# A change to a kernel

A Trainium2 kernel in raw Bass. Each change is traced through the code before it is run; then its result is given, and at the end why.

## The inputs

From the reference program:

~~~python
D_MODEL = 1024
BATCH = 1
SEQ = 128
DEPTH = 1
DEC_BATCH = 1
DEC_SEQ = 1024
PAST_LEN = 256
GRID_W = 64
MIX_WIDTH = D_MODEL
HG_WIDTH = MIX_WIDTH // 2
HG_HEAD_DIM = 128
HG_HEADS = HG_WIDTH // HG_HEAD_DIM
ATT_WIDTH = MIX_WIDTH - HG_WIDTH
HEAD_DIM = 64
N_HEADS = ATT_WIDTH // HEAD_DIM
N_KV_HEADS = 2
KV_WIDTH = N_KV_HEADS * HEAD_DIM
IN_WIDTH = 5 * HG_WIDTH + ATT_WIDTH + 2 * KV_WIDTH
D_FF = 128 * ((8 * D_MODEL // 3 + 127) // 128)
CHUNK = 16
Q_BLOCK = 128
ROPE_THETA = 10000.0
N_MOD = 9
ALPHA = (2.0 * DEPTH) ** 0.25
BETA = (8.0 * DEPTH) ** -0.25
LN_EPS = 1e-6
RMS_EPS = 1e-6
f32 = jnp.float32
kernel_name = "hymba_hgrn2_gqa_macaron_deepnorm_prefix_dit_step"
_drawn_inputs = setup_inputs
def setup_inputs(seed: int = 0) -> dict:
    key = jax.random.key(seed)
    ks = jax.random.split(key, 24)
    nrm = lambda k, shape, scale: scale * jax.random.normal(k, shape, f32)
    d = D_MODEL
    col_scale = jnp.ones((IN_WIDTH,), f32)
    col_scale = col_scale.at[HG_WIDTH:2 * HG_WIDTH].set(BETA).at[IN_WIDTH - KV_WIDTH:].set(BETA)
    return {
        "x_prompt": nrm(ks[0], (BATCH, SEQ, d), 1.0),
        "x_sample": nrm(ks[1], (DEC_BATCH, DEC_SEQ, d), 1.0),
        "cache_k": nrm(ks[2], (DEC_BATCH, DEPTH, PAST_LEN, N_KV_HEADS, HEAD_DIM), 1.0),
        "cache_v": nrm(ks[3], (DEC_BATCH, DEPTH, PAST_LEN, N_KV_HEADS, HEAD_DIM), 0.5),
        "state_hgrn_fwd": nrm(ks[4], (DEC_BATCH, DEPTH, HG_HEADS, HG_HEAD_DIM, HG_HEAD_DIM), 0.5),
        "state_hgrn_bwd": nrm(ks[5], (DEC_BATCH, DEPTH, HG_HEADS, HG_HEAD_DIM, HG_HEAD_DIM), 0.5),
        "c": nrm(ks[6], (DEC_BATCH, d), 1.0),
        "c_ctx": nrm(ks[7], (d,), 1.0),
        "w_mod": nrm(ks[8], (DEPTH, d, N_MOD * d), 0.5 * d ** -0.5),
        "b_mod": nrm(ks[9], (DEPTH, N_MOD * d), 0.02),
        "w_ffn1_in": nrm(ks[10], (DEPTH, d, 2 * D_FF), BETA * d ** -0.5),
        "w_ffn1_out": nrm(ks[11], (DEPTH, D_FF, d), BETA * D_FF ** -0.5),
        "w_ffn2_in": nrm(ks[12], (DEPTH, d, 2 * D_FF), BETA * d ** -0.5),
        "w_ffn2_out": nrm(ks[13], (DEPTH, D_FF, d), BETA * D_FF ** -0.5),
        "w_in": nrm(ks[14], (DEPTH, d, IN_WIDTH), d ** -0.5) * col_scale,
        "w_out": nrm(ks[15], (DEPTH, MIX_WIDTH, d), BETA * MIX_WIDTH ** -0.5),
        "q_norm_g": 1.0 + nrm(ks[16], (DEPTH, HEAD_DIM), 0.05),
        "k_norm_g": 1.0 + nrm(ks[17], (DEPTH, HEAD_DIM), 0.05),
        "hg_norm_g": 1.0 + nrm(ks[18], (DEPTH, HG_WIDTH), 0.05),
        "lb_logits_fwd": nrm(ks[19], (DEPTH + 1, HG_WIDTH), 0.5),
        "lb_logits_bwd": nrm(ks[20], (DEPTH + 1, HG_WIDTH), 0.5),
        "ln_g": 1.0 + nrm(ks[21], (DEPTH, 3, d), 0.05),
        "ln_b": nrm(ks[22], (DEPTH, 3, d), 0.02),
    }
def setup_inputs(seed=0):
    import zlib
    import numpy as np
    out = dict(_drawn_inputs(seed))
    spreads = {}
    factors = {'cache_k': 8.0,
     'cache_v': 8.0,
     'state_hgrn_fwd': 8.0,
     'state_hgrn_bwd': 8.0,
     'w_ffn1_in': 3.286,
     'w_ffn1_out': 3.288,
     'w_ffn2_in': 3.384,
     'w_ffn2_out': 3.376,
     'q_norm_g': 8.0,
     'hg_norm_g': 8.0}
    for name, (base, spread) in spreads.items():
        noise = np.random.default_rng([zlib.crc32(name.encode()), seed]).standard_normal(out[name].shape)
        drawn = base * np.exp(spread * noise) if base else spread * noise
        out[name] = __import__('jax').numpy.asarray(drawn.astype(out[name].dtype))
    for name, factor in factors.items():
        out[name] = (out[name] * factor).astype(out[name].dtype)
    return out
~~~

## The kernel

This version passes the check below. Parts that the changes do not touch are left out, as marked.

~~~python
from contextlib import ExitStack
import numpy as np
import concourse.bass as bass
from concourse import mybir
ALU = mybir.AluOpType
ACT = mybir.ActivationFunctionType
F32 = mybir.dt.float32
F16 = mybir.dt.float16
F32R = mybir.dt.float32r
I32 = mybir.dt.int32
AX_X = mybir.AxisListType.X
P = 128
D = 1024
# ... lines 14 to 16 left out
NT = TOK // P
CTX_T = N_LAT // P
CH = 384
NCH = TOK // CH
TPC = CH // P
FF = 2816
NB = FF // P
GB = 2
NG = NB // GB
# ... lines 26 to 44 left out
class Plan:
    def __init__(self, nc, base):
        self.nc, self.at = nc, base
    def __call__(self, name, shape, dt=F32):
        size = int(np.prod(shape[1:])) * (2 if dt == F16 else 4)
        t = self.nc.alloc_sbuf_tensor_at(name, shape, dt, offset=self.at)
        self.at += (size + 31) // 32 * 32
        assert self.at <= self.nc.sbuf_usable_end, (name, self.at, self.nc.sbuf_usable_end)
        return t
class Chain:
    def __init__(self, eng, sem):
        self.eng, self.sem, self.n = eng, sem, 0
    def __call__(self, ins):
        self.n += 1
        ins.then_inc(self.sem, 1)
        self.eng.wait_ge(self.sem, self.n)
class LoopChain(Chain):
    def begin(self, i, per, before=0):
        self.per, self.n, self.base = per, 0, i * per + before
    def __call__(self, ins):
        self.n += 1
        ins.then_inc(self.sem, 1)
        self.eng.wait_ge(self.sem, self.base + self.n)
    def end(self):
        assert self.n == self.per, self.n
def power_of_two(nc, link, bound, q, s):
    link(nc.vector.tensor_scalar(q.bitcast(I32), bound.bitcast(I32), EXPONENT, None, ALU.bitwise_and))
    link(nc.vector.tensor_scalar(q, q, TINY, FULL, ALU.max, ALU.mult))
    link(nc.vector.reciprocal(s, q))
def spread_max(nc, K, out, column):
    return nc.tensor.matmul(out, column.broadcast_to([P, P]), K.ident[:], start=True, stop=True)
def largest(nc, out, x):
    return nc.vector.tensor_reduce(out, x, AX_X, ALU.max, apply_absolute_value=True)
class Feed:
    def __init__(self, K, ctx, nc, tag, src, tmp, banks, scale_i, shift_i):
        self.K, self.nc, self.src, self.tmp, self.banks = K, nc, src, tmp, banks
        self.scale_i, self.shift_i = scale_i, shift_i
        sem = lambda n: K.semaphore(f"{tag}_{n}")
        self.turned, self.affine, self.hi, self.lo = sem("turned"), sem("affine"), sem("feed_hi"), sem("feed_lo")
    def turn(self, pe, wait_chunk):
        for c in range(NCH):
            wait_chunk(c)
            for k in range(KT):
                n = c * KT + k
                if n >= 4:
                    pe.wait_ge(self.affine, n - 3)
                for j in range(TPC):
                    t = c * TPC + j
                    last = self.nc.tensor.transpose(self.banks[n % 4][:, j * P:(j + 1) * P],
                                                    self.src[:, t, k * P:(k + 1) * P], self.K.ident[:])
                last.then_inc(self.turned, 1)
    def scale(self, act):
        K, nc = self.K, self.nc
        for c in range(NCH):
            for k in range(KT):
                n = c * KT + k
                act.wait_ge(self.turned, n + 1)
                if n >= 2:
                    act.wait_ge(self.lo, n - 1)
                cuts = [(0, CH, 0)] if c < NCH - 1 else [(0, CH - P, 0), (CH - P, CH, 1)]
                for a, b, v in cuts:
                    last = nc.scalar.activation(self.tmp[n % 2][:, a:b], self.banks[n % 4][:, a:b], ACT.Identity,
                                                bias=K.mod[:, self.shift_i * KT + k, v:v + 1],
                                                scale=K.mod[:, self.scale_i * KT + k, v:v + 1])
# ... lines 109 to 121 stand in the diff
        self.res_src, self.out_dst, self.gB, self.bB, self.xo = res_src, out_dst, gB, bB, xo
        sem = lambda n: K.semaphore(f"{tag}_{n}")
        self.gate = place(f"{tag}_gate_rows", [P, 2, D])
        self.xs = place(f"{tag}_residual", [P, D])
        self.st = place(f"{tag}_stats", [P, 2, 6])
        self.mv = place(f"{tag}_meanvar", [P, NT, 2])
        self.rs = place(f"{tag}_rstd", [P, NT])
        self.half = place(f"{tag}_minus_half", [P, 1])
        self.gates, self.rows = sem("gate_rows_loaded"), sem("ln_rows_loaded")
# ... lines 131 to 137 stand in the diff
                         .broadcast_to([P, D])).then_inc(self.gates, 16)
        sp.dma_start(self.xs[:], self.res_src(0)).then_inc(self.res, 16)
        affine_free()
        sp.dma_start(self.gB, K.ln_g[self.ln_i:self.ln_i + 1, :].broadcast_to([P, D])).then_inc(self.rows, 16)
        sp.dma_start(self.bB, K.ln_b[self.ln_i:self.ln_i + 1, :].broadcast_to([P, D])).then_inc(self.rows, 16)
        for t in range(1, NT + 2):
# ... lines 144 to 153 stand in the diff
        nc, v = self.nc, int(t == CTX_T)
        if t == 0:
            dve.wait_ge(self.gates, 32)
        if inv is None:
            ins = nc.vector.tensor_tensor(Y[:, t, :], Y[:, t, :] if src is None else src, self.gate[:, v, :], ALU.mult)
        else:
            ins = nc.vector.scalar_tensor_tensor(Y[:, t, :], src, inv, self.gate[:, v, :], ALU.mult, ALU.mult)
        if freed is not None:
            ins.then_inc(freed, 1)
            dve.wait_ge(freed, t + 1)
        else:
            self.link(ins)
        dve.wait_ge(self.res, 16 * (t + 1))
        nc.vector.scalar_tensor_tensor(Y[:, t, :], self.xs[:], ALPHA, Y[:, t, :], ALU.mult, ALU.add).then_inc(self.res_used, 1)
        dve.wait_ge(self.res_used, t + 1)
        if t:
            dve.wait_ge(self.bn, t)
        for h in range(2):
            self.link(nc.vector.bn_stats(self.st[:, h, :], Y[:, t, h * 512:(h + 1) * 512]))
        nc.vector.bn_aggr(self.mv[:, t, :], self.st[:]).then_inc(self.bn, 1)
    def unit(self, dve, t, Y):
        dve.wait_ge(self.bn, t + 1)
        dve.wait_ge(self.rstd, t + 1)
# ... lines 177 to 182 stand in the diff
            dve.wait_ge(self.stored, 16 * t)
        dve.wait_ge(self.z, t + 1)
        self.link(nc.vector.tensor_tensor(self.xo, Y[:, t, :], self.gB, ALU.mult))
        nc.vector.tensor_tensor(self.xo, self.xo, self.bB, ALU.add).then_inc(self.xo_done, 1)
    def pool(self, gp):
        nc = self.nc
        link = Chain(gp, self.pool_chain)
        link(nc.gpsimd.memset(self.half[:], -0.5))
        def rstd(t):
            gp.wait_ge(self.bn, t + 1)
            link(nc.gpsimd.tensor_scalar(self.rs[:, t:t + 1], self.mv[:, t, 1:2], EPS, None, ALU.add))
            nc.gpsimd.tensor_tensor(self.rs[:, t:t + 1], self.rs[:, t:t + 1], self.half[:], ALU.pow).then_inc(self.rstd, 1)
        for t in range(NT):
            rstd(t)
def modulation_phase(nc, K, place, banks):
    with ExitStack() as ctx:
        sem = lambda n: K.semaphore(f"mod_{n}")
        rows1 = place("param_rows_1", [P, P])
        rows2 = place("param_rows_2", [C_END - P, P])
        silu = place("silu_cond", [P, KT, 2])
        wbuf = [place(f"w_mod_{i}", [P, KT, D]) for i in range(2)]
        tmp = [place(f"mod_tmp_{i}", [P, CH]) for i in range(2)]
        bounce = place("mod_bounce", [P, 2, P])
        ncol = place("mod_scratch", [P, 16, 2])
        bounds = place("mod_bounds", [P, 8])
        feed = Feed(K, ctx, nc, "mod", K.Y, tmp, [banks[i] for i in range(4)], 1, 0)
        p_col, p_mod, p_spread = banks[4], banks[5], K.wide[3]
        rows_in, ident_ok, cols_t, cols_ok, silu_ok = (sem(n) for n in ("rows_in", "ident_ok", "cols_turned", "cols_ok", "silu_ok"))
        w_in = [sem("w_in_even"), sem("w_in_odd")]
        w_used, chain, mod_ok = (sem(n) for n in ("w_used", "chain", "mod_ok"))
        bound_ok, bound_in = sem("bounds_ready"), sem("bounds_spread")
        x_in, pool_chain, r_turned, r_ok, r_out = (sem(n) for n in ("x_in", "pool_chain", "rows_turned", "rows_ok", "rows_out"))
        w_mod = K.w_mod[0].rearrange("(k p) n -> p k n", p=P)
        block = ctx.enter_context(nc.Block())
        @block.sync
        def _(sp):
            vec = lambda a, n: a.rearrange("(j p) -> j p", p=P) if n else a
            sp.dma_start(rows1[C_BMOD:C_LNG, :], K.b_mod[0].rearrange("(j p) -> j p", p=P)).then_inc(rows_in, 16)
            sp.dma_start(rows1[C_LNG:C_LNB, :], K.ln_g.rearrange("l (j p) -> (l j) p", p=P)).then_inc(rows_in, 16)
            sp.dma_start(rows1[C_LNB:C_C, :], K.ln_b.rearrange("l (j p) -> (l j) p", p=P)).then_inc(rows_in, 16)
            sp.dma_start(rows1[C_C:C_CCTX, :], K.c[0].rearrange("(j p) -> j p", p=P)).then_inc(rows_in, 16)
            sp.dma_start(rows2[0:C_LBF - P, :], K.c_ctx.rearrange("(j p) -> j p", p=P)).then_inc(rows_in, 16)
            sp.dma_start(rows2[C_LBF - P:C_LBB - P, :], K.lb_f.rearrange("l (j p) -> (l j) p", p=P)).then_inc(rows_in, 16)
            sp.dma_start(rows2[C_LBB - P:C_HGN - P, :], K.lb_b.rearrange("l (j p) -> (l j) p", p=P)).then_inc(rows_in, 16)
            sp.dma_start(rows2[C_HGN - P:C_END - P, :], K.hg_g[0].rearrange("(j p) -> j p", p=P)).then_inc(rows_in, 16)
            for m in range(N_MOD):
                if m >= 2:
                    sp.wait_ge(w_used, m - 1)
                sp.dma_start(wbuf[m % 2][:], w_mod[:, :, m * D:(m + 1) * D]).then_inc(w_in[m % 2], 16)
                if m == 1:
                    for t in range(NT):
                        sp.dma_start(K.Y[:, t, :], K.x_rows(t)).then_inc(x_in, 16)
            for v in range(2):
                sp.wait_ge(r_ok, v + 1)
                sp.dma_start(K.mod_rows[v].rearrange("(j p) -> j p", p=P), bounce[0:72, v, :]).then_inc(r_out, 16)
            sp.wait_ge(r_out, 32)
        @block.gpsimd
        def _(gp):
            link = Chain(gp, pool_chain)
            link(nc.gpsimd.memset(K.ident[:], 0.0))
            nc.gpsimd.affine_select(out=K.ident[:], in_=K.ident[:], compare_op=ALU.not_equal, fill=1.0, base=0,
                                    pattern=[[-1, P]], channel_multiplier=1).then_inc(ident_ok, 1)
        @block.tensor
        def _(pe):
# ... lines 247 to 266 left out
            feed.turn(pe, lambda c: pe.wait_ge(x_in, 16 * NT) if c == 0 else None)
        @block.scalar
        def _(act):
# ... lines 270 to 276 left out
            feed.scale(act)
        @block.vector
        def _(dve):
# ... lines 280 to 286 left out
            link(largest(nc, bounds[:, 0:1], K.Y[:].rearrange("p t d -> p (t d)")))
# ... lines 288 to 327 left out
            for c in range(NCH):
                feed.rest(dve, c)
def ffn_phase(nc, K, place, banks, tag, w_in, w_out, res_src, out_dst, gate_i, ln_i, feed_i, unit_i):
    with ExitStack() as ctx:
        sem = lambda n: K.semaphore(f"{tag}_{n}")
        Y = K.Y
        win = [[place(f"{tag}_win_{s}_{x}", [P, 2, KT, P], F16) for x in ("hi", "lo")] for s in range(2)]
        raw_at = place.at
        wraw = [place(f"{tag}_win_raw_{s}", [P, 2, KT, P]) for s in range(2)]
        gB = nc.alloc_sbuf_tensor_at(f"{tag}_ln_g_rows", [P, D], F32, offset=raw_at)
        bB = nc.alloc_sbuf_tensor_at(f"{tag}_ln_b_rows", [P, D], F32, offset=raw_at + 4 * D)
        wout = [place(f"{tag}_wout_{x}", [P, GB, D], F16) for x in ("hi", "lo")]
        out_at = place.at
        oraw = [place(f"{tag}_wout_raw_{s}", [P, D]) for s in range(GB)]
        xo = nc.alloc_sbuf_tensor_at(f"{tag}_x_row", [P, D], F32, offset=out_at)
        hf = [place(f"{tag}_h_{x}", [P, GB, TOK]) for x in ("even", "odd")]
        h = [place(f"{tag}_h_{x}", [P, GB, TOK], F16) for x in ("hi", "lo")]
        sa = [place(f"{tag}_silu_{i}", [P, CH]) for i in range(2)]
        rmax, wmax, wq, ws, winv = (place(f"{tag}_win_{n}", [P, 2]) for n in ("row_max", "max", "unit", "scale", "inverse"))
        omax, oq, os_ = (place(f"{tag}_wout_{n}", [P, GB]) for n in ("max", "unit", "scale"))
        hmax = place(f"{tag}_h_max", [P, GB, NCH])
        hrow = place(f"{tag}_h_row_max", [P, GB])
        htop, hall, hq, hs = (place(f"{tag}_h_{n}", [P, 1]) for n in ("top", "all_max", "unit", "scale"))
        hfac = place(f"{tag}_h_factor", [P, GB])
        norm = Norm(K, ctx, nc, tag, place, ln_i, gate_i, res_src, out_dst, gB[:], bB[:], xo[:])
        feed = None
        if feed_i is not None:
            feed = Feed(K, ctx, nc, tag, Y, sa, banks[0:4], *feed_i)
        pa, pu, py = banks[0:2], banks[2:4], banks[4:7]
        h_all, w_all = banks[7][:, 0:P], [banks[7][:, P:2 * P], banks[7][:, 2 * P:3 * P]]
        raw_in = [sem("win_loaded_even"), sem("win_loaded_odd")]
        w_max, w_spread, w_scale, in_hi, in_lo = (sem(n) for n in ("win_max", "win_max_spread", "win_scaled", "win_hi", "win_lo"))
        out_in = [sem("wout_loaded_even"), sem("wout_loaded_odd")]
        o_scale, out_hi, out_lo = sem("wout_scaled"), sem("wout_hi"), sem("wout_lo")
        au, silu, hprod, h_hi, h_lo = sem("au_ready"), sem("silu_done"), sem("h_done"), sem("h_hi"), sem("h_lo")
        h_max, h_spread, h_scale = sem("h_max"), sem("h_max_spread"), sem("h_scaled")
        y_ready, y_added, chain = sem("y_ready"), sem("y_added"), sem("chain")
        wi_v = w_in[0].rearrange("(k p) (s n) -> p s k n", p=P, s=2)
        wo_v = w_out[0].rearrange("(b p) n -> p b n", p=P)
        block = ctx.enter_context(nc.Block())
        UPG = GB * NCH
        HPG = 2 * NT
        @block.sync
        def _(sp):
            def load_in(blk, par):
                for s in range(2):
                    sp.dma_start(wraw[par][:, s], wi_v[:, s, :, bass.ds(blk * P, P)]).then_inc(raw_in[par], 16)
            def load_out(blk, par):
                sp.dma_start(oraw[par][:], wo_v[:, bass.ds(blk, 1), :]).then_inc(out_in[par], 16)
            def group(i):
                sp.wait_ge(in_lo, i * GB + 2)
                load_in(i * GB + 3, 1)
                sp.wait_ge(in_lo, i * GB + 3)
                load_in(i * GB + 4, 0)
                sp.wait_ge(out_lo, i * GB + GB)
                for b in range(GB):
                    load_out(i * GB + (GB + b), b)
            load_in(0, 0)
            load_in(1, 1)
            for b in range(GB):
                load_out(b, b)
            sp.wait_ge(in_lo, 1)
            load_in(2, 0)
            group(0)
            with sp.Fori(1, NG - 2, 1) as i:
                group(i)
            sp.wait_ge(in_lo, NB - 2)
            load_in(NB - 1, 1)
# ... lines 396 to 402 stand in the diff
                blk = i * GB + b
                u = i * UPG + (b * NCH + c)
                if c == 0:
                    pe.wait_ge(in_lo, blk + 1)
                pe.wait_ge(hprod, u + 1)
                s = (b * NCH + c) % 2
                for half, bank in ((0, pa[s]), (1, pu[s])):
                    n = 0
                    for k in range(KT):
                        for w, a in PASSES:
                            last = nc.tensor.matmul(bank[:, 0:CH], win[b][w][:, half, k, :],
                                                    K.A[a][:, k, c * CH:(c + 1) * CH],
                                                    start=(n == 0), stop=(n == 3 * KT - 1))
                            n += 1
                last.then_inc(au, 1)
            def spread_win(blk, par):
                pe.wait_ge(w_max, blk + 1)
                pe.wait_ge(w_scale, blk)
                spread_max(nc, K, w_all[par], rmax[:, par:par + 1]).then_inc(w_spread, 1)
            def spread_h(i, last=False):
                pe.wait_ge(h_max, i + 1)
                pe.wait_ge(w_scale, i * GB + (GB if last else GB + 1))
                spread_max(nc, K, h_all, htop[:]).then_inc(h_spread, 1)
            def down(i):
                pe.wait_ge(out_lo, i * GB + GB)
                for t in range(NT):
                    pe.wait_ge(h_lo, i * UPG + GB * (t // TPC + 1))
                    for half in range(2):
                        m = 2 * t + half
                        pe.wait_ge(y_added, i * HPG + m + 1)
                        n = 0
                        for b in range(GB):
                            for a, w in PASSES:
                                last = nc.tensor.matmul(py[m % 3], h[a][:, b, t * P:(t + 1) * P],
                                                        wout[w][:, b, half * 512:(half + 1) * 512],
                                                        start=(n == 0), stop=(n == 3 * GB - 1))
                                n += 1
                        last.then_inc(y_ready, 1)
            def group(i, first=False, last=False):
                up(i, 0, 0)
                if not first:
                    spread_h(i - 1)
                spread_win(i * GB + 1, 1)
                up(i, 0, 1)
                up(i, 0, 2)
                if not last:
                    if not first:
                        pe.wait_ge(h_scale, i)
                    pe.wait_ge(w_scale, i * GB + 2)
                    spread_win(i * GB + 2, 0)
                if not first:
                    down(i - 1)
                for c in range(NCH):
                    up(i, 1, c)
            pe.wait_ge(w_max, 1)
            spread_max(nc, K, w_all[0], rmax[:, 0:1]).then_inc(w_spread, 1)
            group(0, first=True)
            with pe.Fori(1, NG - 1, 1) as i:
                group(i)
            group(NG - 1, last=True)
            spread_h(NG - 1, last=True)
            down(NG - 1)
            if feed:
                feed.turn(pe, lambda c: pe.wait_ge(norm.z, TPC * (c + 1)))
        @block.scalar
        def _(act):
# ... lines 469 to 508 left out
            if feed:
                feed.scale(act)
        @block.vector
        def _(dve):
# ... lines 513 to 525 left out
            def win_lo(blk, par):
                dve.wait_ge(in_hi, blk + 1)
                nc.vector.scalar_tensor_tensor(win[par][1][:], wraw[par][:], ws[:, par:par + 1], win[par][0][:],
                                               ALU.mult, ALU.subtract).then_inc(in_lo, 1)
# ... lines 530 to 563 left out
            def hidden_lo(i, par):
                for c in range(NCH):
                    for b in range(GB):
                        at = slice(c * CH, (c + 1) * CH)
                        dve.wait_ge(h_hi, i * UPG + (c * GB + b + 1))
                        nc.vector.scalar_tensor_tensor(h[1][:, b, at], hf[par][:, b, at], hfac[:, b:b + 1], h[0][:, b, at],
                                                       ALU.mult, ALU.subtract).then_inc(h_lo, 1)
            def add(i, t, fresh=False):
                for half in range(2):
                    m = 2 * t + half
                    dst = Y[:, t, half * 512:(half + 1) * 512]
                    dve.wait_ge(y_ready, i * HPG + m + 1)
                    if fresh:
                        ins = nc.vector.tensor_scalar(dst, py[m % 3], hq[:], None, ALU.mult)
                    else:
                        ins = nc.vector.scalar_tensor_tensor(dst, py[m % 3], hq[:], dst, ALU.mult, ALU.add)
                    ins.then_inc(y_added, 1)
            def group(i, par, n, first=False, fresh=False, last=False):
                if not last:
                    win_max(i * GB + 2, 0, n + 1)
                if not first:
                    dve.wait_ge(h_lo, i * UPG - UPG)
                product(i, par, 0, 0)
                if not first:
                    hidden_scale(i - 1)
                win_scale(i * GB + 1, 1)
                if not first:
                    hidden_lo(i - 1, 1 - par)
                win_lo(i * GB + 1, 1)
                product(i, par, 0, 1)
                product(i, par, 0, 2)
                if not last:
                    win_scale(i * GB + 2, 0)
                if not first:
                    if not fresh:
                        dve.wait_ge(y_added, (i - 1) * HPG + 3)
                    for t in range(NT):
                        add(i - 1, t, fresh)
                if not last:
                    win_lo(i * GB + 2, 0)
                wout_scale(i)
                product(i, par, 1, 0)
                wout_lo(i)
                product(i, par, 1, 1)
                if not last:
                    win_max(i * GB + 3, 1, n + 1)
                product(i, par, 1, 2)
                hidden_max(i)
            link.begin(0, 0)
            win_max(0, 0, 0)
            win_max(1, 1, 0)
            win_scale(0, 0)
            win_lo(0, 0)
            group(0, 0, 0, first=True)
            link.at = link.n
            per = 24
            link.begin(1, per, link.at - per)
            group(1, 1, 1, fresh=True)
            link.end()
            with dve.Fori(2, NG - 1, 2) as i:
                link.begin(i, per, link.at - per)
                group(i, 0, i)
                link.end()
                link.begin(i + 1, per, link.at - per)
                group(i + 1, 1, i + 1)
                link.end()
            link.begin(NG - 1, per, link.at - per)
            group(NG - 1, 0, NG - 1, last=True)
            hidden_scale(NG - 1, last=True)
            hidden_lo(NG - 1, 0)
            norm.start(dve)
            for t in range(NT + 1):
                if t < NT:
                    add(NG - 1, t)
                    dve.wait_ge(y_added, (NG - 1) * HPG + 2 * t + 5)
# ... lines 639 to 647 stand in the diff
def qkv_phase(nc, K, place, banks):
    NH10 = NH + NKV
    with ExitStack() as ctx:
        sem = lambda n: K.semaphore(f"qkv_{n}")
        W = 256
        pieces = [5 * HGW + m * W for m in range((QW + 2 * KVW) // W)]
        NP = len(pieces)
        wraw = [place(f"qkv_w_raw_{m}", [P, KT, W]) for m in range(2)]
        w = [[place(f"qkv_w_{s}_{x}", [P, KT, W], F16) for x in ("hi", "lo")] for s in range(2)]
        rmax, wmax, wq, ws, winv = (place(f"qkv_w_{n}", [P, NP]) for n in ("row_max", "max", "unit", "scale", "inverse"))
        p_spread = banks[4:7]
        sq = [place(f"qkv_square_{i}", [P, NH10 * DH]) for i in range(2)]
        ra, rb = place("qkv_rope_a", [P, NH10 * DH]), place("qkv_rope_b", [P, NH10 * DH])
        g = place("qk_norm_rows", [P, 2, DH])
        tab = place("rope_tables", [P, 2, NT, DH])
        ss = place("qkv_square_sums", [P, NT, NH10])
        half = place("qkv_minus_half", [P, NH10])
        raw_in = [sem("w_loaded_even"), sem("w_loaded_odd")]
        hi, lo, acc, left = sem("w_hi"), sem("w_lo"), sem("accumulated"), sem("left_psum")
        w_max, w_spread, w_scale = sem("w_max"), sem("w_max_spread"), sem("w_scaled")
        consts, squared, summed, rstd, roped, chain, pchain, cached = (
            sem(n) for n in ("consts", "squared", "summed", "rstd", "roped", "chain", "pool_chain", "cache_stored"))
        wv = K.w_mix[0].rearrange("(k p) n -> p k n", p=P)
        block = ctx.enter_context(nc.Block())
        @block.sync
        def _(sp):
            def load(m):
                col = pieces[m]
                sp.dma_start(wraw[m % 2][:], wv[:, :, col:col + W]).then_inc(raw_in[m % 2], 16)
            load(0)
            load(1)
            sp.dma_start(g[:, 0, :], K.q_g.broadcast_to([P, DH])).then_inc(consts, 16)
            sp.dma_start(g[:, 1, :], K.k_g.broadcast_to([P, DH])).then_inc(consts, 16)
            for i in range(2):
                sp.dma_start(tab[:, i], K.rope[i].rearrange("(t p) d -> p t d", p=P)).then_inc(consts, 16)
            sp.wait_ge(lo, 1)
            load(2)
            sp.wait_ge(left, 3 * NT)
            sp.dma_start(K.new_v, K.V[:, CTX_T, :]).then_inc(cached, 16)
            sp.wait_ge(roped, NT)
            sp.dma_start(K.new_k, K.QK[:, CTX_T, QW:]).then_inc(cached, 16)
            sp.wait_ge(cached, 32)
        @block.tensor
        def _(pe):
            def bounce(m):
                pe.wait_ge(w_max, m + 1)
                spread_max(nc, K, p_spread[m][:, 0:P], rmax[:, m:m + 1]).then_inc(w_spread, 1)
            bounce(0)
            bounce(1)
            for m in range(NP):
                pe.wait_ge(lo, m + 1)
                for t in range(NT):
                    u = m * NT + t
                    if (m, t) == (0, 4):
                        pe.wait_ge(w_scale, 2)
                        bounce(2)
                    if u >= 4:
                        pe.wait_ge(left, u - 3)
                    n = 0
                    for k in range(KT):
                        for a, x in PASSES:
                            last = nc.tensor.matmul(banks[u % 4][:, 0:W], K.A[a][:, k, t * P:(t + 1) * P],
                                                    w[m % 2][x][:, k, :], start=(n == 0), stop=(n == 3 * KT - 1))
# ... lines 711 to 786 left out
def attention_phase(nc, K, place, banks):
    HPK = NH // NKV
    with ExitStack() as ctx:
        sem = lambda n: K.semaphore(f"att_{n}")
# ... lines 791 to 799 left out
        assert spare.at <= K.o_at + 4 * HGH * TOK
# ... lines 801 to 852 left out
        def needs_queries(cur):
            return cur is not None and cur["kv"] == 0
# ... lines 855 to 1012 left out
def hgrn_phase(nc, K, place, banks):
    with ExitStack() as ctx:
        sem = lambda n: K.semaphore(f"scan_{n}")
# ... lines 1016 to 1043 left out
        stored, chain, pchain = sem("states_stored"), sem("chain"), sem("pool_chain")
# ... lines 1045 to 1064 left out
        def after(d, c):
            if c == (LSC - 1, 0)[d]:
                return None
            if c == (NSC - 1, LSC)[d]:
                return fin[d][:]
            return S[:, c + (1, -1)[d], :]
        block = ctx.enter_context(nc.Block())
        @block.sync
        def _(sp):
# ... lines 1074 to 1076 left out
            def final(h):
                for d, dst in enumerate((K.new_f, K.new_b)):
                    sp.dma_start(dst[bass.ds(h, 1)].rearrange("o k v -> (o k) v"), fin[d][:]).then_inc(stored, 16)
            def load(h, b):
                sp.dma_start(raw[:, b], wv[:, :, COLS[b] + h * P:COLS[b] + (h + 1) * P]).then_inc(raw_in, 16)
# ... lines 1082 to 1086 left out
            for b in range(NBLK):
                load(0, b)
            initial(0)
            spread_max(0)
            for b in range(NBLK):
                sp.wait_ge(w_lo, b + 2)
                load(1, b)
            spread_max(1)
            for h in range(HGH):
                if h + 2 < HGH:
                    for b in range(NBLK):
                        sp.wait_ge(w_lo, (h + 1) * NBLK + b + 2)
                        load(h + 2, b)
# ... lines 1100 to 1106 left out
            sp.wait_ge(stored, HGH * 32 + 32)
# ... lines 1108 to 1127 left out
        def _(pe):
# ... lines 1129 to 1154 left out
            def scan_round(h, d, r, nxt):
# ... lines 1156 to 1158 left out
                gaps = fill[3 * d + r] if nxt is not None else [(), (), ()]
# ... lines 1160 to 1200 left out
            def scan_head(h, nxt):
# ... lines 1202 to 1208 left out
                if nxt is not None:
# ... lines 1210 to 1218 left out
        def _(act):
# ... lines 1220 to 1269 left out
            def scan_head(h, nxt):
                some = lambda f, *a: f(nxt, *a) if nxt is not None else None
# ... lines 1272 to 1317 left out
        def _(dve):
            for s, credit in ((w_lo, 1), (am_s, 1), (st_s, 2), (o_s, 2), (oe_s, 1), (u_s, 1), (stored, 32), (v_ok, 1)):
# ... lines 1320 to 1394 left out
            def states(h, d, r, js):
                for j in js:
# ... lines 1397 to 1399 left out
                    for c in range(CPT) if d == 0 else range(CPT - 1, -1, -1):
                        n = t * CPT + c
                        if after(d, n) is not None:
                            link(nc.vector.scalar_tensor_tensor(after(d, n), before(d, n), sc[d][:, 1, n:n + 1],
                                                                ub[p % 2][:, c * P:(c + 1) * P], ALU.mult, ALU.add))
                    dve.sem_inc(st_s, 1)
            def norm(h):
# ... lines 1407 to 1415 left out
            def scan_head(h, nxt, more=False):
                some = lambda f, *a: f(nxt, *a) if nxt is not None else None
# ... lines 1418 to 1423 left out
                dve.wait_ge(stored, h * 32 + 32)
# ... lines 1425 to 1456 left out
                norm(h)
# ... lines 1458 to 1478 left out
def mix_out_phase(nc, K, place, banks):
    with ExitStack() as ctx:
        sem = lambda n: K.semaphore(f"mixout_{n}")
        Y = K.Y
# ... lines 1483 to 1487 left out
        gB, bB, xo = (place(f"mixout_{n}", [P, D]) for n in ("ln_g_rows", "ln_b_rows", "x_row"))
        norm = Norm(K, ctx, nc, "mixout", place, 1, 5, K.x1_rows, K.x2_rows, gB[:], bB[:], xo[:])
        feed = Feed(K, ctx, nc, "mixout", Y, tmp, banks[0:4], 7, 6)
        py = K.wide[2:4]
# ... lines 1492 to 1498 left out
        def _(sp):
            sp.dma_start(raw[:], wv).then_inc(raw_in, 16)
            norm.load(sp, lambda: None)
        @block.tensor
        def _(pe):
            pe.wait_ge(o_max, 1)
            spread_max(nc, K, banks[0][:, 0:P], otop[:]).then_inc(o_spread, 1)
            for t in range(NT):
                if t >= 2:
                    pe.wait_ge(y_taken, t - 1)
                n = 0
                for k in range(KT):
                    if t == 0:
                        pe.wait_ge(w_lo, k + 1)
                        pe.wait_ge(o_lo, k + 1)
                    for a, w in PASSES:
                        for half in range(2):
                            last = nc.tensor.matmul(py[t % 2][:, half * 512:(half + 1) * 512],
                                                    K.A[a][:, k, t * P:(t + 1) * P], wo[w][:, k, half * 512:(half + 1) * 512],
                                                    start=(n == 0), stop=(n == 3 * KT - 1))
                        n += 1
                last.then_inc(y_ready, 1)
            feed.turn(pe, lambda c: pe.wait_ge(norm.z, TPC * (c + 1)))
        @block.scalar
        def _(act):
            act.wait_ge(w_scale, 1)
            for k in range(KT):
                nc.scalar.activation(wo[0][:, k, :], raw[:, k, :], ACT.Copy, scale=ws[:, k:k + 1]).then_inc(w_hi, 1)
            act.wait_ge(o_scale, 1)
            for k in range(KT):
                nc.scalar.activation(K.A[0][:, k, :], K.O[:, k, :], ACT.Copy, scale=ofac[:, k:k + 1]).then_inc(o_hi, 1)
            feed.scale(act)
        @block.vector
        def _(dve):
            link = Chain(dve, chain)
            link(largest(nc, omax[:], K.O[:]))
            dve.wait_ge(raw_in, 16)
            link(largest(nc, wmax[:], raw[:]))
            link(nc.vector.tensor_scalar(wq[:].bitcast(I32), wmax[:].bitcast(I32), EXPONENT, None, ALU.bitwise_and))
            link(nc.vector.tensor_scalar(wq[:], wq[:], TINY, FULL, ALU.max, ALU.mult))
            nc.vector.reciprocal(ws[:], wq[:]).then_inc(w_scale, 1)
            link(nc.vector.tensor_tensor(omax[:], omax[:], wq[:], ALU.mult))
            nc.vector.tensor_reduce(otop[:], omax[:], AX_X, ALU.max).then_inc(o_max, 1)
            def w_rest(k):
                dve.wait_ge(w_hi, k + 1)
                nc.vector.scalar_tensor_tensor(wo[1][:, k, :], raw[:, k, :], ws[:, k:k + 1], wo[0][:, k, :],
                                               ALU.mult, ALU.subtract).then_inc(w_lo, 1)
            for k in range(KT // 2):
                w_rest(k)
            dve.wait_ge(o_spread, 1)
            link(nc.vector.tensor_reduce(oall[:], banks[0][:, 0:P], AX_X, ALU.max))
            power_of_two(nc, link, oall[:], oq[:], os_[:])
            nc.vector.tensor_scalar(ofac[:], wq[:], os_[:], None, ALU.mult).then_inc(o_scale, 1)
            for k in range(KT // 2, KT):
                w_rest(k)
            dve.wait_ge(o_scale, 1)
            for k in range(KT):
                dve.wait_ge(o_hi, k + 1)
                nc.vector.scalar_tensor_tensor(K.A[1][:, k, :], K.O[:, k, :], ofac[:, k:k + 1], K.A[0][:, k, :],
                                               ALU.mult, ALU.subtract).then_inc(o_lo, 1)
            norm.start(dve)
            dve.wait_ge(o_lo, KT)
            for t in range(NT + 1):
                if t < NT:
                    dve.wait_ge(y_ready, t + 1)
# ... lines 1564 to 1569 stand in the diff
        def _(gp):
            norm.pool(gp)
def rope_tables(np):
    half = DH // 2
    inv = 10000.0 ** (-np.arange(0, half, 2, dtype=np.float32) / half)
    n = np.arange(N_LAT)
    row = (n // GRID_W).astype(np.float32)[:, None] * inv
    col = (n % GRID_W).astype(np.float32)[:, None] * inv
    cos = np.concatenate([np.cos(row), np.cos(row), np.cos(col), np.cos(col)], 1)
    sin = np.concatenate([-np.sin(row), np.sin(row), -np.sin(col), np.sin(col)], 1)
    tab = np.stack([np.concatenate([cos, np.ones((N_CTX, DH))]), np.concatenate([sin, np.zeros((N_CTX, DH))])])
    return tab.astype(np.float32)
class Kernel:
    def semaphore(self, name):
        self.held.append(self.nc.alloc_semaphore(name))
        return self.held[-1]
    def clear_semaphores(self):
        self.nc.clear_and_free_semaphores(self.held)
        self.nc.all_engine_barrier()
        self.held = []
def program(nc, K):
    K.nc, K.held = nc, []
    place = Plan(nc, (nc.sbuf_base + 63) // 64 * 64)
    K.ident = place("ident", [P, P])
    K.mod = place("mod_cols", [P, 72, 2])
    K.cols = place("param_cols", [P, C_END])
    K.lbd = place("lb_logit_difference", [P, 2, HGH])
    K.unit_a = place("act_units", [P, 3])
    K.A = [place("act_hi", [P, KT, TOK], F16), place("act_lo", [P, KT, TOK], F16)]
    K.o_at = place.at
    K.Y = place("Y", [P, NT, D])
    phase = place.at
    mix = Plan(nc, K.o_at)
    K.O = mix("mix_out_T", [P, KT, TOK])
    mix_at = mix.at
    K.QK = mix("qk_rows", [P, NT, QW + KVW])
    K.V = mix("v_rows", [P, NT, KVW])
    att_at = mix.at
    K.scan_links = 91
    with ExitStack() as ctx:
        psum = ctx.enter_context(nc.psum_tensor("psum", [P, 4096], F32))
        K.score_banks = psum[:, 0:2560]
        K.wide = [psum[:, 1024 * i:1024 * (i + 1)] for i in range(4)]
        banks = [psum[:, 512 * i:512 * (i + 1)] for i in range(8)]
        K.mod_rows = nc.dram_tensor("mod_rows", (2, N_MOD * D), F32).ap()
        K.spread = nc.dram_tensor("partition_maxima", (8, P), F32).ap()
        x1 = nc.dram_tensor("x_after_1", (TOK, D), F32).ap()
        x2 = nc.dram_tensor("x_after_2", (TOK, D), F32).ap()
        K.x_rows = lambda t: K.x_sample[0, t * P:(t + 1) * P, :] if t < CTX_T else K.x_prompt[0]
        K.x1_rows = lambda t: x1[t * P:(t + 1) * P, :]
        K.x2_rows = lambda t: x2[t * P:(t + 1) * P, :]
        y_rows = lambda t: K.y_sample[0, t * P:(t + 1) * P, :] if t < CTX_T else K.y_prompt[0]
        modulation_phase(nc, K, Plan(nc, phase), banks)
        ffn_phase(nc, K, Plan(nc, phase), banks, "ffn1", K.w1_in, K.w1_out, K.x_rows, K.x1_rows, 2, 0, (4, 3), 0)
        qkv_phase(nc, K, Plan(nc, att_at), banks)
        attention_phase(nc, K, Plan(nc, att_at), banks)
        K.clear_semaphores()
        hgrn_phase(nc, K, Plan(nc, mix_at), banks)
        mix_out_phase(nc, K, Plan(nc, phase), banks)
        ffn_phase(nc, K, Plan(nc, phase), banks, "ffn2", K.w2_in, K.w2_out, K.x2_rows, y_rows, 8, 2, None, 2)
_INS = {"x_prompt": "x_prompt", "x_sample": "x_sample", "cache_k": "cache_k", "cache_v": "cache_v",
        "state_f": "state_hgrn_fwd", "state_b": "state_hgrn_bwd", "c": "c", "c_ctx": "c_ctx",
# ... lines 1632 to 1660 left out
~~~

## The check

Each version is built for the chip and then run in the instruction-level simulator with its race detector on. The run must end, and the outputs must be finite and agree with the reference within bounds. A version can fail by a data race, a semaphore race, a deadlock, NaN or inf, wrong values, a read of memory that it has not written, or a refusal by the build. The simulator fills memory that was never written with NaN and refuses most reads of bytes that still belong to an earlier tile.

## Change 1, to the kernel above

~~~diff
--- before.py
+++ after.py
@@ -109,13 +109,15 @@
                 last.then_inc(self.affine, 1)
                 act.wait_ge(self.affine, n + 1)
                 nc.scalar.activation(K.A[0][:, k, c * CH:(c + 1) * CH], self.tmp[n % 2][:], ACT.Copy).then_inc(self.hi, 1)
-    def rest(self, dve, c):
+    def rest(self, dve, c, after=None):
         K, nc = self.K, self.nc
         for k in range(KT):
             n = c * KT + k
             dve.wait_ge(self.hi, n + 1)
             nc.vector.tensor_tensor(K.A[1][:, k, c * CH:(c + 1) * CH], self.tmp[n % 2][:],
                                     K.A[0][:, k, c * CH:(c + 1) * CH], ALU.subtract).then_inc(self.lo, 1)
+            if after is not None:
+                after(c, k)
 class Norm:
     def __init__(self, K, ctx, nc, tag, place, ln_i, gate_i, res_src, out_dst, gB, bB, xo):
         self.K, self.nc, self.ln_i, self.gate_i = K, nc, ln_i, gate_i
@@ -131,7 +133,7 @@
         self.res, self.res_used = sem("residual_loaded"), sem("residual_used")
         self.chain, self.bn, self.rstd, self.z = sem("norm_chain"), sem("bn_done"), sem("rstd_done"), sem("z_done")
         self.pool_chain, self.xo_done, self.stored = sem("pool_chain"), sem("xo_done"), sem("x_stored")
-    def load(self, sp, affine_free):
+    def load(self, sp, affine_free, rows_late=False):
         K = self.K
         for v in range(2):
             sp.dma_start(self.gate[:, v, :], K.mod_rows[v:v + 1, self.gate_i * D:(self.gate_i + 1) * D]
@@ -144,10 +146,14 @@
             if t < NT:
                 sp.wait_ge(self.res_used, t)
                 sp.dma_start(self.xs[:], self.res_src(t)).then_inc(self.res, 16)
-            if t >= 2:
-                sp.wait_ge(self.xo_done, t - 1)
-                sp.dma_start(self.out_dst(t - 2), self.xo).then_inc(self.stored, 16)
+            if t >= 2 and not rows_late:
+                self.store(sp, t - 2)
+        for t in range(NT if rows_late else 0):
+            self.store(sp, t)
         sp.wait_ge(self.stored, 16 * NT)
+    def store(self, sp, t):
+        sp.wait_ge(self.xo_done, t + 1)
+        sp.dma_start(self.out_dst(t), self.xo).then_inc(self.stored, 16)
     def start(self, dve):
         self.link = Chain(dve, self.chain)
     def sums(self, dve, t, Y, src=None, freed=None, inv=None):
@@ -177,6 +183,8 @@
         nc = self.nc
         nc.vector.tensor_scalar(Y[:, t, :], Y[:, t, :], self.mv[:, t, 0:1], self.rs[:, t:t + 1],
                                 ALU.subtract, ALU.mult).then_inc(self.z, 1)
+    def finish(self, dve, t, Y):
+        nc = self.nc
         if t == 0:
             dve.wait_ge(self.rows, 32)
         else:
@@ -396,7 +404,7 @@
             sp.wait_ge(out_lo, NB - GB)
             for b in range(GB):
                 load_out(NB - GB + b, b)
-            norm.load(sp, lambda: sp.wait_ge(in_lo, NB))
+            norm.load(sp, lambda: sp.wait_ge(in_lo, NB), rows_late=feed is not None)
         @block.tensor
         def _(pe):
             def up(i, b, c):
@@ -639,9 +647,12 @@
                     norm.sums(dve, t, Y)
                 if t >= 1:
                     norm.unit(dve, t - 1, Y)
+                    if not feed:
+                        norm.finish(dve, t - 1, Y)
             if feed:
+                at = {2: 0, 5: 1, 7: 2}
                 for c in range(NCH):
-                    feed.rest(dve, c)
+                    feed.rest(dve, c, lambda c, k: norm.finish(dve, c * TPC + at[k], Y) if k in at else None)
         @block.gpsimd
         def _(gp):
             norm.pool(gp)
@@ -1564,6 +1575,7 @@
                     norm.sums(dve, t, Y, src=py[t % 2], freed=y_taken, inv=oq[:])
                 if t >= 1:
                     norm.unit(dve, t - 1, Y)
+                    norm.finish(dve, t - 1, Y)
             for c in range(NCH):
                 feed.rest(dve, c)
         @block.gpsimd
~~~

### Trace

1. Diff in order.
- `Feed.rest` gains `after=None`, called as `after(c, k)` following each `K.A[1]` write that increments `lo`.
- `Norm.load` gains `rows_late=False`. The store pair (`xo_done` wait, DMA of `self.xo`, `stored` +16) moves into `Norm.store(sp, t)`. With `rows_late`, all stores follow the residual loop.
- `Norm.unit` is cut after the `z` increment. The rest (`rows`/`stored` wait, `z` wait, two ops through `xo`, `xo_done`) becomes `finish`.
- `ffn_phase` sync: `rows_late=feed is not None`.
- `ffn_phase` vector: `finish` directly after `unit` if there is no feed, else through `at = {2: 0, 5: 1, 7: 2}` inside `feed.rest`.
- `mix_out_phase` vector: `finish` directly after `unit`.

2. Callers. There are two `Norm` users. ffn2 has `feed_i` None, so `feed` is None, `rows_late` is False, and `finish` follows `unit`: the old instruction sequence. `mix_out_phase` calls `norm.load(sp, lambda: None)` with early stores and calls `finish` at once: also the old sequence. There t>=2 stored t-2 after `xo_done` t-1, and `store(sp, t - 2)` waits for (t-2)+1 = t-1, the same number. `modulation_phase` passes no `after`, so it is unchanged. Only ffn1 changes its order.

3. Does every row get finished once, in order? The attention layout has 1024 + 128 = 1152 tokens, so NT = 9, NCH = 3, TPC = 3, and D = 1024 gives KT = 8. Chunk 0: k=2 gives t=0, k=5 gives t=1, k=7 gives t=2. Chunk 1 gives 3, 4, 5; chunk 2 gives 6, 7, 8. That is 0 to 8 ascending, all 9. The lambda's own `c` and `k` shadow the loop variable, and it is called immediately. The local `at` does not disturb `hidden_lo`, which assigns its own `at`, and `link.at` is an attribute. Lines 513 to 525 and 530 to 563 are unprinted.

4. Can the sync queue and the vector queue block each other? In ffn1, sync issues the gate rows and residual 0, waits `in_lo` NB, loads `gB` and `bB`, then runs t=1..10. Only t=1..8 act, each on `res_used` t, which `sums(t-1)` raises. None of the `sums` calls now depends on a store. Sync then reaches `store(0)`, waiting for `xo_done` 1. Vector reaches `finish(0)` after rest n=2, waits `rows` 32 (already issued), and raises `xo_done` to 1. `finish(1)` waits `stored` 16, supplied by `store(0)`. Middle: `finish(4)` waits 64, supplied by stores 0 to 3. Last: `finish(8)` waits 128, raises `xo_done` to 9, `store(8)` brings `stored` to 144, and sync waits 16·9 = 144. Every number is met.

5. Can the feed ring stall on a `finish`? The scalar engine waits `lo` n-1, PE waits `affine` n-3, and vector waits `hi` n+1. Rest n=2 needs `hi` 3, which needs `lo` 1 from rest n=0. A `finish` placed after rest n waits only on `stored`, `rows`, `z` and its own chain. None depends on a later feed step, since sync waits on nothing from the feed. The delay is finite.

6. Waits lost between `unit(t-1)` and what follows in ffn1: `rows`/`stored`, `z` t, and the chain wait after the `gB` product. What relied on them? Next come `add(NG-1, t+1)` and `sums(t+1)`, which write Y row t+1, while `unit` writes row t-1: disjoint. `st` reuse is covered by `if t: dve.wait_ge(self.bn, t)`. The `mv` and `rs` columns are per t. The read of Y after `add` is covered by the retained `y_added` wait: 3 credits plus 2(t+1) gives 2t+5, matching the expression. `xs` is covered by `res` and `res_used`. `unit` itself still waits `bn` and `rstd` t+1.

7. Does the `finish` read of Y see completed data? `unit` wrote row t and attached `z`; `finish` keeps `dve.wait_ge(self.z, t + 1)`. The Trainium skill's VectorE page says the DRAIN after every op does not make a same-engine read-after-write safe, so the read of Y must be ordered, and this wait does it. `z` is incremented only by `unit`, on one strict-FIFO engine, so z >= t+1 identifies units 0..t.

8. PE reads Y for chunk c after `norm.z` >= 3(c+1). Units 7 and 8 may now run without a vector self-wait on `z` between them. They increment from one in-order engine, so value 9 still means both completed. PE and `finish` then both only read Y, and nothing in this phase writes Y after `unit(8)`.

9. Is `xo` free for longer use? It sits at `out_at`, over the first `oraw`. The last wout work precedes `down(NG-1)`, because PE waits `out_lo` there, and `add` waits on PE's `y_ready`. `finish(0)` comes later still. `xo` reuse: `finish(t)` waits `stored` 16t, and store t is not issued until `xo_done` t+1, so one store is in flight and no partial counts mix. The Trainium skill's DMA page warns that two DMAs in flight on one semaphore can fill each other's count; the alternation excludes it. Within `finish`, the product goes through `self.link`, which waits before the `bB` add reads `xo`.

10. Do `gB` and `bB` survive into the feed? They overlay `wraw`, whose last loads are complete before `in_lo` NB. Feed uses `sa` for `tmp`, `K.A` for output and banks 0 to 3; none of these is `wraw` or `oraw`. `finish` has only SBUF operands, so it adds no PSUM conflict.

11. The norm chain counter. `Chain.n` advances in trace order and vector executes in the same order. `finish` increments now come after all `sums` increments, and each `link` waits on its own running total. Pool does not use this semaphore.

12. Phase end. The final `finish(8)` comes after rest n=23. Sync holds the block until `stored` 144, so x1 is complete in DRAM before `mix_out_phase` reads it, and `xo` has been read out before the qkv phase reuses the space. No allocation or semaphore is added, so space does not change.

13. Weighing. Every moved read keeps its own wait, the index map covers all rows, and no cycle appears. The riskiest access is the late `finish` in ffn1 reading Y and rewriting `xo` amid the feed; `dve.wait_ge(self.z, t + 1)` and `dve.wait_ge(self.stored, 16 * t)` close it. The forecast is a pass.

Verdict before the run: it passes the check (chance of passing: 94 in 100).

### Result

The version passed the check. It also gave the right result on a Trainium2 chip.

## Why change 1 passed

A near version deadlocked:

~~~text
DeadlockException: Deadlock detected!
simulate(): machine quiescent with 34 timeline(s) still parked — deadlock:
  core 0 I-1227: parked on SemWait { wait: SyncWait { sync_type: semaphore, id: 130, ant_name: Some("ffn1_xo_done"), wait_mode: sem_ge_imm, wait_value: Some(1), wait_reg: None }, receive_overhead_ns: 0 }
  core 0 I-2616: parked on SemWait { wait: SyncWait { sync_type: semaphore, id: 157, ant_name: Some("ffn1_y_added"), wait_mode: sem_ge_imm, wait_value: Some(192), wait_reg: None }, receive_overhead_ns: 29 }
[cut]
~~~

From that version to this one:

~~~diff
--- before.py
+++ after.py
@@ -134,5 +134,5 @@
         self.chain, self.bn, self.rstd, self.z = sem("norm_chain"), sem("bn_done"), sem("rstd_done"), sem("z_done")
         self.pool_chain, self.xo_done, self.stored = sem("pool_chain"), sem("xo_done"), sem("x_stored")
-    def load(self, sp, affine_free):
+    def load(self, sp, affine_free, rows_late=False):
         K = self.K
         for v in range(2):
@@ -147,8 +147,12 @@
                 sp.wait_ge(self.res_used, t)
                 sp.dma_start(self.xs[:], self.res_src(t)).then_inc(self.res, 16)
-            if t >= 2:
-                sp.wait_ge(self.xo_done, t - 1)
-                sp.dma_start(self.out_dst(t - 2), self.xo).then_inc(self.stored, 16)
+            if t >= 2 and not rows_late:
+                self.store(sp, t - 2)
+        for t in range(NT if rows_late else 0):
+            self.store(sp, t)
         sp.wait_ge(self.stored, 16 * NT)
+    def store(self, sp, t):
+        sp.wait_ge(self.xo_done, t + 1)
+        sp.dma_start(self.out_dst(t), self.xo).then_inc(self.stored, 16)
     def start(self, dve):
         self.link = Chain(dve, self.chain)
@@ -401,5 +405,5 @@
             for b in range(GB):
                 load_out(NB - GB + b, b)
-            norm.load(sp, lambda: sp.wait_ge(in_lo, NB))
+            norm.load(sp, lambda: sp.wait_ge(in_lo, NB), rows_late=feed is not None)
         @block.tensor
         def _(pe):
~~~

The split moves ffn1's `finish` calls, which raise `xo_done`, into `feed.rest`, after every `norm.sums`. The place to break is the sync queue, where residual loads once shared a loop with the stores that wait on `xo_done`.

The near version kept that sharing. At t=2 sync issued residual 2 and then stopped on `sp.wait_ge(self.xo_done, t - 1)`, value 1: the first parked wait in the message. Residual 3 lay behind it. The vector queue ran `add(NG - 1, 3)` and then needed `dve.wait_ge(self.res, 16 * (t + 1))`, 64, with only 48 supplied. `finish(0)` came later still.

The second parked wait fits. PE waits for `i * HPG + m + 1` = 180 + 11 + 1 = 192. Adds for rows 0 to 3 bring `y_added` to 3 + 180 + 8 = 191; the starting 3 is inferred from the `2 * t + 5` wait. The message does not print the vector queue's parked wait, so that link is likely.

Here `if t >= 2 and not rows_late` takes the stores out of the residual loop, and `rows_late=feed is not None` applies this only to ffn1. The rule comes from the code: a queue runs its waits in order, so no load that a `sums` needs may sit behind a store whose `finish` comes after that `sums` on the vector queue.

The trace in hindsight. The forecast was right. Step 4 decided it: "None of the `sums` calls now depends on a store." Its numbers recount correctly: eight further residual loads, `xo_done` ending at 9, `stored` at 16·9 = 144. Step 3's row map gives 0 to 8 once each, and step 12's last rest is n = 2·8 + 7 = 23. The 3 credits in step 6 and the token count in step 3 rest on left-out lines, inferred from the 2t+5 wait and the input shapes. The pass and the chip result agree with step 5's finding that the feed ring does not stall.

To carry over. When a consumer step is postponed past a whole loop on one engine, check the queue that feeds that loop: any wait on the postponed step's semaphore must come after every load the loop still needs.
